# A change to a kernel

A Trainium2 kernel in raw Bass. Each change is traced through the code before it is run; then its result is given, and at the end why.

## The inputs

From the reference program:

~~~python
D_MODEL = 1024
BATCH = 1
SEQ = 512
DEPTH = 2
HEAD_DIM = 64
ROPE_THETA = 10000.0
EPS = 1e-6
N_MIXERS = 2
DIL_GROUPS = ((128, 1), (512, 4), (2048, 16))
N_DIL_GROUPS = len(DIL_GROUPS)
DIL_HEADS = D_MODEL // HEAD_DIM
DIL_WIDTH = DIL_HEADS * HEAD_DIM
DIL_IN = 3 * N_DIL_GROUPS * DIL_WIDTH + DIL_WIDTH
DIFF_HEADS = D_MODEL // HEAD_DIM // 2
DIFF_QK_DIM = HEAD_DIM
DIFF_V_DIM = 2 * HEAD_DIM
DIFF_WIDTH = DIFF_HEADS * DIFF_V_DIM
DIFF_QK_WIDTH = 2 * DIFF_HEADS * DIFF_QK_DIM
DIFF_IN = 2 * DIFF_QK_WIDTH + 2 * DIFF_WIDTH
Q_BLOCK = 128
N_DIL_LAYERS = (DEPTH + 1) // 2
N_DIFF_LAYERS = DEPTH // 2
MEM_LEN = 256
MIX_WIDTH = D_MODEL
ML_HEADS = 4
ML_WIDTH = MIX_WIDTH // 2
ML_HD = ML_WIDTH // ML_HEADS
ML_CHUNK = 64
RG_WIDTH = MIX_WIDTH - ML_WIDTH
RG_BLOCKS = 4
RG_BW = RG_WIDTH // RG_BLOCKS
RG_CONV = 4
RG_C = 8.0
IN_COLS = 4 * ML_WIDTH + 2 * ML_HEADS + 2 * RG_WIDTH
SW_HEADS = 16
SW_KV_HEADS = 4
SW_HD = D_MODEL // SW_HEADS
SW_WINDOW = 128
X_HEADS = 4
def setup_inputs(seed=0):
    out = dict(first_inputs(seed))
    for name, value in second_inputs(seed + 1).items():
        if name != "x":
            out[name + "_2"] = value
    return out
def setup_inputs(seed=0):
    import zlib
    import numpy as np
    out = dict(_drawn_inputs(seed))
    spreads = {}
    factors = {'diff_lambda_q2': 3.062,
     'diff_lambda_k2': 8.0,
     'ev_conv_b_2': 3.679,
     'ev_rg_ba_2': 8.0,
     'ev_rg_bx_2': 8.0,
     'od_sinks_2': 3.437,
     'g_mix_post_2': 4.487,
     'g_x_pre_2': 4.908,
     'g_x_post_2': 4.224,
     'g_mem_2': 3.17,
     'g_ff_pre_2': 4.633,
     'g_ff_post_2': 4.893}
    for name, (base, spread) in spreads.items():
        noise = np.random.default_rng([zlib.crc32(name.encode()), seed]).standard_normal(out[name].shape)
        drawn = base * np.exp(spread * noise) if base else spread * noise
        out[name] = __import__('jax').numpy.asarray(drawn.astype(out[name].dtype))
    for name, factor in factors.items():
        out[name] = (out[name] * factor).astype(out[name].dtype)
    return out
~~~

## The kernel

This version passes the check below. Parts that the changes do not touch are left out, as marked.

~~~python
import math
from contextlib import ExitStack
import numpy as np
import concourse.bass as bass
from concourse import mybir
F32 = mybir.dt.float32
F32R = mybir.dt.float32r
BF16 = mybir.dt.bfloat16
I32 = mybir.dt.int32
ALU = mybir.AluOpType
ACT = mybir.ActivationFunctionType
AX = mybir.AxisListType.X
S = 512
# ... lines 14 to 51 left out
def build(nc, x, mem, positions, tiles, cols, post, consts, masks, maskd_in, rgw, out, upto="all"):
    ctx = ExitStack()
    with ctx:
# ... lines 55 to 59 left out
        F = sb("F", [P, KT, S])
# ... lines 61 to 86 left out
        PS = ctx.enter_context(nc.psum_tensor("PS", [P, 8, 512], F32))
# ... lines 88 to 118 left out
        uh_ready = sem("uh_ready")
        u_ready = sem("u_ready")
# ... lines 121 to 148 left out
        class Count:
            def __init__(self):
                self.n = {}
            def get(self, key):
                return self.n.get(key, 0)
            def add(self, key, k=1):
                self.n[key] = self.n.get(key, 0) + k
# ... lines 156 to 169 left out
        LIN = {"dil": 0, "diff": 80, "ev": 112, "x0": 137, "sw": 153, "x1": 165}
# ... lines 171 to 217 left out
        def sraw(a): return wk(512 * (a % 2))
# ... lines 219 to 222 left out
        def sq_(t): return wk(3072 + 512 * t)
# ... lines 224 to 268 left out
        def early(heads):
            first = [(0, t, k) for k in range(heads) for t in range(3)] + [(0, 3, k) for k in range(heads)]
            return first + [(0, t, k) for k in range(heads, 7) for t in range(TT)]
        SW_EARLY = [(0, t, k) for k in range(6) for t in (2, 0, 1)] + [(0, 3, k) for k in range(6)]
        SW_EARLY += [(0, t, 6) for t in range(TT)] + [(1, 2, 0), (1, 2, 1)] + [(0, t, 7) for t in range(TT)]
        EV_EARLY = [(0, t, k) for k in range(7) for t in range(TT)] + [(1, 2, k) for k in range(6)]
        EV_EARLY += [(0, t, 7) for t in range(TT)]
        DIL_EARLY = early(7) + [(1, 0, 0), (1, 0, 1)] + [(0, t, 7) for t in range(TT)]
        DIFF_EARLY = [(0, t, k) for k in range(2) for t in range(2)] + [(0, 2, 0), (0, 2, 1)] + early(6)[6:15]
        DIFF_EARLY += [(0, 3, k) for k in range(4)] + [(0, t, 5) for t in range(3)] + [(0, 3, 4), (0, 3, 5)]
        DIFF_EARLY += [(1, 0, k) for k in range(4)] + [(0, t, 6) for t in range(TT)]
        DIFF_EARLY += [(1, 0, 4), (1, 0, 5)] + [(0, t, 7) for t in range(TT)]
        def fo_bank(p): return (OB, TB1)[p]
        def o_bank(k): return (OB, XB)[k % 2]
        def sw_bank(k): return SB0 if k >= 24 else (SB0, 0)[k % 2]
        xn = wk(8192, 4096).rearrange("p (t n) -> p t n", t=TT)
        Y0 = {"x0": 20, "sw": 36, "x1": 44}
        FF_Y0 = [0, 64]
        block = ctx.enter_context(nc.Block())
        @block.sync
        def _(sp):
            def load(n, s, again=True):
                src = tiles[n] if isinstance(n, int) else tiles[bass.ds(n, 1)].rearrange("a p n -> (a p) n")
                for h in range(2):
                    hc = slice(512 * h, 512 * h + 512)
                    if again:
                        sp.wait_ge(lo_ready, n * 2 + (h - 3))
                    sp.dma_start(raw[:, s, hc], src[:, hc]).then_inc(loaded[s][h], 16)
            sp.dma_start(colv[:, :], cols).then_inc(consts_in, 16)
            for t in range(TT):
                sp.dma_start(H[:, t, :], x[t * P:(t + 1) * P, :]).then_inc(x_in[t], 16)
                if t == 0:
                    sp.dma_start(cst[:, :], consts).then_inc(consts_in, 16)
            for s in range(2):
                load(s, s, again=False)
            sp.dma_start(maskn[:, :], masks).then_inc(masks_in, 16)
            sp.dma_start(maskd[:, :], maskd_in.bitcast(BF16)).then_inc(masks_in, 16)
            sp.dma_start(pos[:, :], positions.partition_broadcast(P)).then_inc(masks_in, 16)
            sp.dma_start(rgw_sb[:, :, :], rgw).then_inc(masks_in, 16)
            def swap_halves(src, a, evac):
                sp.wait_ge(lin_evac, evac)
                for at in range(0, P, 32):
                    to = at ^ 32
                    sp.dma_start(swp(a)[to:to + 32, :], src[at:at + 32, :]).then_inc(halves_swapped[a % 2], 16)
            for n in range(2, 5):
                load(n, n % 2)
            with sp.Fori(0, HP) as i:
                for j in range(10):
                    load(i * 10 + (j + 5), (j + 5) % 2)
                    if j < 6:
                        swap_halves(draw(j), j, i * 10 + (j + 1))
            for n in range(N_D + 5, BASE["diff"] + 5):
                load(n, n % 2)
            with sp.Fori(0, HP) as i:
                for j in range(4):
                    n = i * 4 + (BASE["diff"] + j + 5)
                    load(n, (BASE["diff"] + j + 5) % 2)
                    if j < 2:
                        swap_halves(fraw(j), j, i * 4 + (LIN["diff"] + j + 1))
            def loads(first, end):
                with sp.Fori(0, (end - first) // 2) as i:
                    for s in range(2):
                        load(i * 2 + (first + s), (first + s) % 2)
                if (end - first) % 2:
                    load(end - 1, (end - 1) % 2)
            if on("sw"):
                loads(BASE["diff_out"] + 5, BASE["sw"] + 5)
                for m in range(12):
                    load(BASE["sw"] + m + 5, (BASE["sw"] + m + 5) % 2)
                    if m in (2, 3):
                        sp.wait_ge(aux_taken, AUX["sw"] + m - 1)
                        for at in (0, 64):
                            sp.dma_start(skm(m - 2)[64 - at:128 - at, :], skp(m - 2)[at:at + 64, :])\
                                .then_inc(keys_mirrored[m - 2], 16)
                    else:
                        swap_halves(sraw(m), m, LIN["sw"] + m + 1)
                loads(BASE["sw"] + 17, n_tiles)
            else:
                loads(BASE["diff_out"] + 5, n_tiles)
            sp.wait_ge(out_done, 16 * TT)
        @block.gpsimd
        def _(pool):
            def rest(n, slot, s, weights=None):
                for h in range(2):
                    hc = slice(512 * h, 512 * h + 512)
                    pool.wait_ge(hi_ready, n * 2 + (h + 1))
                    if weights is not None and h == 0:
                        pool.wait_ge(probs_ready, weights)
                    nc.gpsimd.tensor_tensor(w_of(wl, slot)[:, hc], raw[:, s, hc], w_of(wh, slot)[:, hc].bitcast(F32),
                                            ALU.subtract).then_inc(lo_ready, 1)
            with pool.Fori(0, N_D // D_TILES) as i:
                for j in range(D_TILES):
                    rest(i * D_TILES + j, j % D_RING, j % 2)
            def rests(first, end):
                turns = (end - first) // G_RING
                if turns:
                    with pool.Fori(0, turns) as i:
                        for j in range(G_RING):
                            rest(i * G_RING + (first + j), slot_of(first + j), (first + j) % 2)
                for n in range(first + turns * G_RING, end):
                    rest(n, slot_of(n), n % 2)
            if on("sw"):
                in_units = BASE["sw"] + 9
                rests(N_D, in_units)
                for t in range(7):
                    n = in_units + t
                    rest(n, slot_of(n), n % 2, weights=UNIT["sw"] + 4 * t + 4)
                rests(in_units + 7, n_tiles)
            else:
                rests(N_D, n_tiles)
        @block.tensor
        def _(pe):
            c = Count()
            def three(out, hi_w, lo_w, hi_x, lo_x, start, stop, w_is_lhs=True):
                for m, (w, v) in enumerate(((hi_w, hi_x), (hi_w, lo_x), (lo_w, hi_x))):
                    a, b = (w, v) if w_is_lhs else (v, w)
                    last = nc.tensor.matmul(out, a, b, start=start and m == 0, stop=stop and m == 2)
                return last
            def feature_tile(n, slot, bank, lin, width=S, first_u=None, taken=lin_evac, leaves=False, at=0):
                wait(pe, taken, lin - 1)
                for k in range(KT):
                    if k % 4 == 0:
                        pe.wait_ge(lo_ready, n * 2 + (k // 4 + 1))
                    if first_u is not None:
                        pe.wait_ge(u_ready, first_u + max(k, 2) + 1)
                    ks = slice(k * P, (k + 1) * P)
                    last = three(PS[:, bank, 0:width], w_of(wh, slot)[:, ks], w_of(wl, slot)[:, ks],
                                 uh[:, k, at:at + width], ul[:, k, at:at + width], k == 0, k == KT - 1)
                    if leaves and k < KT - 1:
                        last.then_inc(rows_read, 1)
                last.then_inc(tile_used, 1)
            def norm_transposes(nt):
                for t in range(nt):
                    pe.wait_ge(xn_ready, c.add("xn"))
                    for k in range(KT):
                        last = nc.tensor.transpose(PS[:, k, t * P:(t + 1) * P], xn[:, t, k * P:(k + 1) * P], ident)
                        if t == nt - 1:
                            last.then_inc(tr_ready, 1)
                return 8 * (c.add("u") - 1)
            def half_transposes(half, banks=PLAIN):
                for t in range(2):
                    pe.wait_ge(xn_ready, c.add("xn"))
                    for k in (0, 2, 1, 3, 4, 6, 5, 7):
                        last = nc.tensor.transpose(half_ps(half, k, banks)[:, t * P:(t + 1) * P],
                                                   xn[:, 2 * half + t, k * P:(k + 1) * P], ident)
                        if t == 1 and k % 4 >= 2:
                            last.then_inc(tr_ready, 1)
                return 8 * (c.add("u") - 1)
            def half_tiles(n, half, u0, banks, parts=[(m, 0, KT) for m in range(4)]):
                cs = slice(256 * half, 256 * half + 256)
                for m, k0, k1 in parts:
                    slot = slot_of(n + m)
                    for k in range(k0, k1):
                        if half == 0 and k % 4 == 0:
                            pe.wait_ge(lo_ready, (n + m) * 2 + k // 4 + 1)
                        if m == 0:
                            pe.wait_ge(u_ready, u0 + max(k, 2) + 1)
                        ks = slice(k * P, (k + 1) * P)
                        last = three(PS[:, banks[m], cs], w_of(wh, slot)[:, ks], w_of(wl, slot)[:, ks],
                                     uh[:, k, cs], ul[:, k, cs], k == 0, k == KT - 1)
                    if half:
                        last.then_inc(tile_used, 1)
            def first_tiles(n, u0, taken=y_copied, evacuated=None, banks=PLAIN):
                half_tiles(n, 0, u0, banks, [(0, 0, KT), (1, 0, KT), (2, 0, KT), (3, 0, 4)])
                pe.wait_ge(taken, c.get("out") if evacuated is None else evacuated)
                u1 = half_transposes(1, banks)
                half_tiles(n, 0, u0, banks, [(3, 4, KT)])
                half_tiles(n, 1, u1, banks)
            def scores(U, parts, ahead=1):
                wait(pe, max_ready, U + 1 - ahead)
                for o, q, k, first, last in parts:
                    ins = nc.tensor.matmul(o, q, k, start=first, stop=last)
                ins.then_inc(scores_ready, 1)
            def transposes(U, ps, srcs, ahead=1):
                wait(pe, pt_ready, U + 1 - ahead)
                pe.wait_ge(probs_ready, U + 1)
                for n, a in enumerate(srcs):
                    last = nc.tensor.transpose(ps[:, n * P:(n + 1) * P], a, ident)
                last.then_inc(pt_psum, 1)
            def chain(out, pairs):
                for n, (a, b) in enumerate(pairs):
                    last = nc.tensor.matmul(out, a, b, start=n == 0, stop=n == len(pairs) - 1)
                return last
            def tok_block(n, slot0, K, banks, u0=None, free=None, rows=None, t0=0):
                xh, xl = rows or (uh, ul)
                for j in range(K // 2):
                    slot = (slot0 + j) % G_RING
                    for t, b in enumerate(banks):
                        if free is not None and j == 0:
                            wait(pe, y_evac, free(t))
                        for kk in range(2):
                            k = 2 * j + kk
                            if t == 0:
                                pe.wait_ge(lo_ready, n * 2 + (2 * j + kk + 1))
                            if u0 is not None and t == 0:
                                pe.wait_ge(u_ready, u0 + k + 1)
                            ws = slice(kk * 512, kk * 512 + 512)
                            ts = slice((t0 + t) * P, (t0 + t + 1) * P)
                            last = three(PS[:, b, :], w_of(wh, slot)[:, ws], w_of(wl, slot)[:, ws],
                                         xh[:, k, ts], xl[:, k, ts], k == 0, k == K - 1, w_is_lhs=False)
                        if j == K // 2 - 1 and t < len(banks) - 1:
                            last.then_inc(bank_done, 1)
                    last.then_inc(tile_used, 1)
            def last_tokens(n, piece, turn_rows, begun=0, order=FORTH):
                if begun:
                    pieces = [(0, j) for j in range(begun // 2, 3)] + [(1, 0), (1, 1), (1, 2), (0, 3), (1, 3)]
                else:
                    pieces = [(t, j) for t in range(2) for j in range(4)]
                for t, j in pieces:
                    if t == 0:
                        pe.wait_ge(lo_ready, 2 * (n + j + 1))
                    last = piece(order[t], j)
                    if j == 3:
                        last.then_inc(bank_done, 1)
                for at, (t, j) in enumerate(((2, 0), (3, 0), (2, 1), (3, 1), (2, 2), (2, 3), (3, 2), (3, 3))):
                    last = piece(order[t], j)
                    if t == 2 and j == 3:
                        last.then_inc(bank_done, 1)
                        u0 = turn_rows()
                    elif t == 3:
                        last.then_inc(tile_used, 1)
                return u0
            def begin(n, u0, pieces, banks=MOVED):
                for nb, t, k in pieces:
                    at = n + 4 * nb
                    slot, ts, ws = slot_of(at + k // 2), slice(t * P, (t + 1) * P), slice(k % 2 * 512, k % 2 * 512 + 512)
                    if nb or t in (0, 2):
                        pe.wait_ge(lo_ready, 2 * at + k + 1)
                        pe.wait_ge(u_ready, u0 + k + 1)
# ... lines 498 to 501 left out
                    elif nb == 0 and k == KT - 1:
                        ins.then_inc(bank_done, 1)
            def out_projection(name, begun=0, mem=False, free=None):
# ... lines 505 to 519 left out
                def turn_rows():
                    pe.wait_ge(y_copied, c.get("out") - 4)
# ... lines 522 to 525 left out
            def dil_scores(A, ap, n, banks=(SB0, SB1), ahead=1):
                lo, hi = max(n - 1, 0) * P, (n + 1) * P
                heads = [slice(0, 64), slice(64, 128)]
                parts = [(PS[:, banks[h], lo - (n - 1) * P:2 * P],
                          dq(ap, 0)[h64, n * P:hi], dk(ap, 0)[h64, lo:hi], True, True)
                         for h, h64 in enumerate(heads)]
                parts += [(PS[32 * r:32 * r + 32, banks[h], 128 + g * P:128 + g * P + hi // 4],
                           dq(ap, g)[h64, n * P + 32 * r:n * P + 32 * r + 32], dk(ap, g)[h64, r:hi:4], True, True)
                          for g in (1, 2) for r in range(4) for h, h64 in enumerate(heads)]
# ... lines 535 to 543 left out
            def dil_pv(A, ap):
# ... lines 545 to 547 left out
                heads = [slice(0, 64), slice(64, 128)]
                for n in range(TT):
                    for h, h64 in enumerate(heads):
# ... lines 551 to 553 left out
                for n in range(1, TT):
                    for h, h64 in enumerate(heads):
# ... lines 556 to 558 left out
                for g in (1, 2):
                    for r in range(4):
                        for h, h64 in enumerate(heads):
# ... lines 562 to 566 left out
            def dil_stage(L, A, par):
                ap = 1 - par
                for j in range(10):
                    if L is not None:
                        feature_tile(L * 10 + j, j % D_RING, j % 2, L * 10 + j,
                                     first_u=u_dil if isinstance(L, int) and L == 0 and j == 0 else None,
# ... lines 573 to 591 left out
            def dil_last(A, par):
# ... lines 593 to 595 left out
                pe.wait_ge(lin_evac, LIN["diff"])
# ... lines 597 to 648 left out
            def diff_stage(L, A, par):
                ap = 1 - par
                former = A is not None and not (isinstance(A, int) and A == 0)
                for j in range(4):
# ... lines 653 to 655 left out
                    else:
                        feature_tile(L * 4 + (BASE["diff"] + j), (slot_of(BASE["diff"]) + j) % G_RING, j % 2,
                                     L * 4 + (LIN["diff"] + j), leaves=isinstance(L, int) and L == 7 and j == 3)
                    if A is not None and j >= 2:
                        diff_values(A, ap, j - 2)
                    elif former:
# ... lines 662 to 664 left out
                    elif former:
                        diff_transposes(A - 1, par, 3)
                    if A is not None:
                        if j == 0:
                            if isinstance(A, int) and A == 0:
                                pe.wait_ge(lin_evac, LIN["diff"] + 4)
                            pe.wait_ge(aux_taken, A * 3 + (AUX["diff"] + 2))
                        diff_scores(A, ap, j)
                    if j == 3:
                        pe.wait_ge(lin_evac, L * 4 + (LIN["diff"] + 3))
# ... lines 675 to 680 left out
            def diff_last():
                n, u0 = BASE["diff_out"], 8 * (c.add("u") - 1)
                pe.wait_ge(lin_evac, LIN["ev"])
# ... lines 684 to 724 left out
            def attend(name, units, between=None, tiles=None):
# ... lines 726 to 732 left out
                def unit_scores(n):
# ... lines 734 to 737 left out
                    if units[n].get("keys") is not None:
                        pe.wait_ge(units[n]["keys"], 32)
                    scores(U + n, units[n]["scores"], ahead=1 if n == 0 else units[n].get("ahead", 2))
# ... lines 741 to 762 left out
            if on("ev"):
                b = BASE["ev"]
                def ev_tile(m):
                    if m == 0:
                        first_tiles(b, u_ev, banks=MOVED)
                    elif m >= 4:
                        feature_tile(b + m, slot_of(b + m), m % 2, LIN["ev"] + m, leaves=m == 24)
# ... lines 770 to 776 left out
                def ml_scores(k):
                    h, n = k // 4, k % 4
                    pe.wait_ge(lin_evac, LIN["ev"] + 11 + 4 * h)
# ... lines 780 to 791 left out
                for m in range(25):
# ... lines 793 to 808 left out
                    if m >= 12 and m % 4 == 0:
                        h = m // 4 - 3
                        pe.wait_ge(lin_evac, LIN["ev"] + m)
# ... lines 812 to 824 left out
                pe.wait_ge(lin_evac, LIN["ev"] + 25)
# ... lines 826 to 843 left out
            def cross(l, u0):
                name = f"x{l}"
                b, L0 = BASE[name], LIN[name]
                for m in range(8):
                    feature_tile(b + m, slot_of(b + m), m % 2, L0 + m, width=MEM, at=MEM,
                                 first_u=u0 if m == 0 else None)
                pe.wait_ge(y_copied, c.get("out"))
# ... lines 851 to 934 left out
            if on("sw"):
                b = BASE["sw"]
                first_tiles(b, u_sw, taken=y_evac, evacuated=FF_Y0[0] + 64)
                for m in (4, 5):
                    feature_tile(b + m, slot_of(b + m), m % 2, LIN["sw"] + m)
                    a = m - 2
                    pe.wait_ge(lin_evac, LIN["sw"] + a + 1)
# ... lines 942 to 945 left out
                def quarter(n):
# ... lines 947 to 950 left out
                    if q == 0 and m > 6:
                        pe.wait_ge(lin_evac, LIN["sw"] + m)
# ... lines 953 to 960 left out
                def sw_unit(t, n):
# ... lines 962 to 965 left out
                    return dict(
                        scores=[(PS[:, sw_bank(k) + m, 0:w], sq_(t)[64 * m:64 * m + 64, n * P:(n + 1) * P],
# ... lines 968 to 978 left out
                def between(n):
                    if n < 22:
                        quarter(n + 2)
                        if n == -1:
                            pe.wait_ge(lin_evac, LIN["sw"] + 6)
                        return
                    if n == 22:
                        pe.wait_ge(lin_evac, LIN["sw"] + 12)
# ... lines 987 to 993 left out
        def _(act):
# ... lines 995 to 1014 left out
            def norm_squares(src, nt, first=False, waits=True):
                for t in range(nt) if isinstance(nt, int) else nt:
                    if first:
                        act.wait_ge(x_in[t], 16)
                    elif src is H and waits:
# ... lines 1020 to 1028 left out
            def half_hi(gain, half, banks=PLAIN):
                for k in range(KT):
                    if k % 4 < 2:
                        act.wait_ge(tr_ready, c.add("tr"))
                    else:
                        act.wait_ge(u_ready, c.get("u") + k - 1)
# ... lines 1035 to 1040 left out
            def split_read_rows(k0, k1):
                for k in range(k0, k1):
                    act.wait_ge(rows_read, c.get("rows") + k + 1)
# ... lines 1044 to 1125 left out
            def pt(U, dst, src):
                act.wait_ge(pt_psum, U + 1)
                wait(act, pv_done, U - 1)
                nc.scalar.activation(dst, src, ACT.Copy).then_inc(pt_ready, 1)
            def gate_tile(n, dst, dexp, bank, used_gate, scale=1.0):
                act.wait_ge(tile_used, n + 1)
                wait(act, gate_ready, used_gate)
                nc.scalar.activation(dst, PS[:, bank, :], ACT.Copy, scale=scale)
                nc.scalar.activation(dexp, PS[:, bank, :], ACT.Tanh, scale=0.5)
                nc.scalar.drain().then_inc(lin_evac, 1)
            def take(n, dst, bank, bias=None, width=S):
                act.wait_ge(tile_used, n + 1)
                if bias is None:
                    nc.scalar.activation(dst, PS[:, bank, 0:width], ACT.Copy).then_inc(lin_evac, 1)
                else:
                    nc.scalar.activation(dst, PS[:, bank, 0:width], ACT.Identity, bias=bias).then_inc(lin_evac, 1)
# ... lines 1142 to 1161 left out
            def dil_stage(L, A, par):
                for j in range(10):
# ... lines 1164 to 1173 left out
                    elif j < 9:
# ... lines 1175 to 1220 left out
            def diff_stage(L, A, par):
                ap = 1 - par
                former = A is not None and not (isinstance(A, int) and A == 0)
                for j in range(4):
# ... lines 1225 to 1240 left out
                    elif j == 2:
# ... lines 1242 to 1301 left out
            if on("ev"):
                b = BASE["ev"]
                def ev_tile(m):
# ... lines 1305 to 1308 left out
                    elif m == 4:
                        take(b + m, gif, m % 2, bias=col("b_if"))
                    elif m < 9:
                        take(b + m, F[:, m - 1, :], m % 2)
                    elif m % 4 == 1:
                        take(b + m, eq(m // 4 - 2), m % 2)
                    elif m % 4 == 2:
                        take(b + m, ek(m // 4 - 2), m % 2)
                    elif m % 4 == 3:
# ... lines 1318 to 1335 left out
                def head_hi(p0, p1):
                    for p in range(p0, p1):
                        act.wait_ge(rows_read, c.get("rows") + min(p + 1, KT - 1))
# ... lines 1339 to 1490 left out
            if on("sw"):
                b = BASE["sw"]
                for m in range(6):
# ... lines 1494 to 1497 left out
                    take(b + m, svt(m) if m in (2, 3) else sraw(m), m if m < 4 else m % 2)
# ... lines 1499 to 1507 left out
                def split_heads(k):
                    heads = {20: (0, 1), 21: (1, 3), 22: (3, 4), 23: (4, 5), 26: (5, 6), 30: (6, 7)}.get(k)
                    if heads is None:
                        return
                    act.wait_ge(y_taken, Y0["sw"] + heads[1])
                    for h in range(*heads):
                        act.wait_ge(rows_read, c.get("rows") + h + 1)
                        nc.scalar.activation(uh[:, h, :], F[:, h, :], ACT.Copy).then_inc(uh_ready, 1)
                ex(0)
                for k in range(32):
# ... lines 1518 to 1520 left out
                    if m < 12 and k % 4 == 1:
                        act.wait_ge(aux_taken, AUX["sw"] + m - 1)
                        take(b + m, sraw(m), XB)
# ... lines 1524 to 1539 left out
        def _(dve):
# ... lines 1541 to 1574 left out
            def norm_lo(gain, nt=TT):
                for k in range(KT):
                    dve.wait_ge(uh_ready, c.add("uh"))
                    v.scalar_tensor_tensor(ul[:, k, 0:nt * P], PS[:, k, 0:nt * P], col(gain[0], gain[1] + k),
                                           uh[:, k, 0:nt * P].bitcast(F32), ALU.mult, ALU.subtract)\
                        .then_inc(u_ready, 1)
            def half_lo(gain, half, banks=PLAIN):
                for k in range(KT):
                    dve.wait_ge(uh_ready, c.add("uh"))
                    cs = slice(256 * half, 256 * half + 256)
                    v.scalar_tensor_tensor(ul[:, k, cs], half_ps(half, k, banks), col(gain[0], gain[1] + k),
                                           uh[:, k, cs].bitcast(F32), ALU.mult, ALU.subtract).then_inc(u_ready, 1)
            def last_tokens(scaled, gain, mem_of=None, again=False, banks=PLAIN):
                at = c.get("rms")
# ... lines 1589 to 1610 left out
                half_lo(gain, 1, banks)
            def last_blocks(added, times_gain, gain):
                at = c.get("rms")
                added(0)
                times_gain(0)
                bring(0, at + 1)
                added(1)
                times_gain(1)
                bring(1, at + 3)
                norm_row(H, 0, at + 2)
                norm_row(H, 1, at + 4)
                added(2)
                half_lo(gain, 0)
                added(3)
                times_gain(2)
                bring(2, at + 5)
                times_gain(3)
                bring(3, at + 6)
                norm_row(H, 2, at + 7)
                norm_row(H, 3, at + 8)
                c.add("rms", 8)
                half_lo(gain, 1)
            def split_lo(k0, k1):
                for k in range(k0, k1):
                    dve.wait_ge(uh_ready, c.add("uh"))
                    v.tensor_tensor(ul[:, k, :], F[:, k, :], uh[:, k, :].bitcast(F32), ALU.subtract)\
                        .then_inc(u_ready, 1)
            def bring(t, n_rms, again=False):
                if again:
                    dve.wait_ge(x_in[t], 32)
                dve.wait_ge(rms_ready, n_rms)
                one = slice(t, t + 1)
                inverse(yinv[:, one], yrms[:, one], ynms[:, one], ycor[:, one])
                v.scalar_tensor_tensor(H[:, t, :], Y[:, t, :], yinv[:, one], H[:, t, :], ALU.mult, ALU.add)\
                    .then_inc(h_tile, 1)
            def out_projection(gain, mem_of=None, again=False, begun=False, rows=2):
                banks = out_banks(begun, mem_of is not None)
                if not begun:
                    split_lo(rows, KT)
                if mem_of is not None:
                    norm_rows(xmem, range(2), at=2)
                dve.wait_ge(gain_in, 16 * c.add("gain"))
                c.add("bank", 6)
                def scaled(t, nb=1):
                    dve.wait_ge(y_squared, c.add("ysq"))
                    cols = slice(nb * 512, nb * 512 + 512)
                    v.tensor_tensor(Y[:, t, cols], PS[:, banks[4 * nb + t], :], gB[:, cols], ALU.mult)\
                        .then_inc(y_copied, 1)
                    if nb:
                        step()
                for t in range(TT):
                    scaled(t, 0)
                last_tokens(scaled, gain, mem_of, again, banks)
            def mask_max(U, parts, buffers=2):
                dve.wait_ge(scores_ready, U + 1)
                wait(dve, pt_psum, U + 1 - buffers)
                if not isinstance(U, int):
                    v.memset(dspare, 0.0)
                for sm, ps, mask, scale, out, start in parts:
                    v.tensor_tensor_reduce(sm, ps, mask, -scale, start, ALU.add, ALU.min, out)
                v.drain().then_inc(max_ready, 1)
            def sw_cos(m):
                dve.wait_ge(lin_evac, LIN["sw"] + m + 1)
                v.tensor_tensor(stmp, sraw(m), scos, ALU.mult)
            def sw_turn(dst, m):
                n_swap = 32 + m // 2 + 1 - (m > 3)
                dve.wait_ge(halves_swapped[m % 2], n_swap * 64)
                v.tensor_tensor(dst, swp(m), ssin, ALU.mult)
                step()
                v.tensor_tensor(dst, stmp, dst, ALU.subtract)
                v.drain().then_inc(aux_taken, 1)
            def turn(dst, src, a, n_lin, n_swap, tmp, by_residue=False, between=None):
                def placed(x):
                    return x.rearrange("p (n r i) -> p n i r", n=TT, r=4) if by_residue else x
                def plain(x):
                    return x.rearrange("p (n i r) -> p n i r", n=TT, r=4) if by_residue else x
                dve.wait_ge(lin_evac, n_lin)
                v.tensor_tensor(placed(tmp), plain(src), plain(cosT), ALU.mult)
                if between is not None:
                    between()
                dve.wait_ge(halves_swapped[a % 2], n_swap * 64)
                v.tensor_tensor(placed(dst), plain(swp(a)), plain(sinT), ALU.mult)
                step()
                v.tensor_tensor(dst, tmp, dst, ALU.subtract)
                v.drain().then_inc(aux_taken, 1)
            def silu(dst, g, e, n):
                dve.wait_ge(lin_evac, n)
                v.scalar_tensor_tensor(dst, e, 1.0, g, ALU.add, ALU.mult)
                v.drain().then_inc(gate_ready, 1)
            dve.wait_ge(consts_in, 32)
            v.tensor_tensor(lqk[:, 0:1], col("lq", 0), col("lq", 1), ALU.mult)
            v.tensor_tensor(lqk[:, 1:2], col("lq", 2), col("lq", 3), ALU.mult)
            v.tensor_scalar(tmp16[:, 4:8], col("lam", 0, 4), -1.0, None, ALU.mult)
            step()
            v.tensor_tensor(tmp16[:, 0:4], tmp16[:, 4:8], col("lam", 0, 4), ALU.max)
            v.tensor_scalar(hba, col("ba", 0, 4), 0.5, None, ALU.mult)
            v.tensor_scalar(hbx, col("bx", 0, 4), 0.5, None, ALU.mult)
            v.tensor_scalar(nsink, col("sinks", 0, 16), -1.0, None, ALU.mult)
            v.tensor_scalar(subcol, col("subln"), (1.0 - LAMBDA_INIT) / 2, None, ALU.mult)
            step()
            v.tensor_scalar(tmp16[:, 4:8], tmp16[:, 4:8], 0.0, None, ALU.max)
            v.drain().then_inc(dve_step, 1)
            def setup():
                dve.wait_ge(act_step, 1)
                v.tensor_tensor(tmp16[:, 0:4], tmp16[:, 0:4], tmp16[:, 4:8], ALU.add)
                v.tensor_tensor(neglam, lam2[:, 1:2], lam2[:, 0:1], ALU.subtract)
                step()
                v.tensor_scalar(c8, tmp16[:, 0:4], -8.0, None, ALU.mult)
                v.tensor_scalar(nc8, tmp16[:, 0:4], 8.0, None, ALU.mult)
                v.tensor_scalar(neglam, neglam, -LAMBDA_INIT, None, ALU.add)
                step()
            norm_rows(H)
            norm_lo(("norm_pre", 0))
            def dil_consume(L, a, par):
                if a < 6:
                    turn((dk if a % 2 else dq)(par, a // 2), draw(a), a, L * 10 + (a + 1), L * 3 + (a // 2 + 1), dtmp,
                         by_residue=a % 2 == 0)
                else:
                    dve.wait_ge(aux_ready, L * 3 + (a - 5))
                    v.tensor_copy(dv(par, a - 6).rearrange("p t n -> p (t n)"), PS[:, XB, :]).then_inc(aux_taken, 1)
            def dil_result(A, ap):
                dve.wait_ge(pv_done, A * 4 + 4)
                dst = F[:, A, :] if isinstance(A, int) else \
                    F[:, bass.ds(A, 1), :].rearrange("p a n -> p (a n)")
                v.tensor_tensor(dst.rearrange("p (n i r) -> p n r i", n=TT, r=4),
                                PS[:, OB, :].rearrange("p (n r i) -> p n r i", n=TT, r=4),
                                dgate(ap).rearrange("p (n i r) -> p n r i", n=TT, r=4), ALU.mult).then_inc(y_taken, 1)
            def dil_max(A, n, banks=(SB0, SB1)):
                mask_max(A * 4 + n, [(dsm(n)[:, h, :], PS[:, banks[h], :], maskd[:, 512 * n:512 * n + 512], 0.125,
                                      negmax(n)[:, h:h + 1], BIG) for h in range(2)])
            def dil_weights(A, n):
                dve.wait_ge(exp_ready, A * 4 + (n + 1))
                v.reciprocal(rden, den(n))
                step()
# ... lines 1745 to 1814 left out
            def diff_result(A, p):
                dve.wait_ge(head_tr, A + 1)
                dst = F[:, A, :] if isinstance(A, int) else \
                    F[:, bass.ds(A, 1), :].rearrange("p a n -> p (a n)")
                v.scalar_tensor_tensor(dst, PS[:, TB0, :], subcol, fgate(p), ALU.mult, ALU.mult)
# ... lines 1820 to 1837 left out
            def diff_rotate(L, a, par, between=None):
                turn((fk if a else fq)(par), fraw(a), a, L * 4 + (LIN["diff"] + a + 1), L + 25, ftmp, between=between)
# ... lines 1840 to 1842 left out
            def diff_stage(L, A, par):
                ap = 1 - par
                former = A is not None and not (isinstance(A, int) and A == 0)
                if A is not None:
# ... lines 1847 to 1851 left out
                    silu(fgate(ap), fgraw, fgexp, A * 4 + (LIN["diff"] + 4))
# ... lines 1853 to 1872 left out
            def diff_last():
# ... lines 1874 to 1891 left out
                silu(fgate(1), fgraw, fgexp, 7 * 4 + (LIN["diff"] + 4))
# ... lines 1893 to 1909 left out
            if on("ev"):
                L0 = LIN["ev"]
# ... lines 1912 to 2005 left out
                def head_lo(p0, p1):
                    for p in range(p0, p1):
                        dve.wait_ge(uh_ready, c.add("uh"))
                        v.tensor_tensor(ul[:, p, :], F[:, EV_HEADS[p], :], uh[:, p, :].bitcast(F32), ALU.subtract)\
                            .then_inc(u_ready, 1)
# ... lines 2011 to 2060 left out
            def angles():
# ... lines 2062 to 2064 left out
                for dst, turn, quarter in ((ssin, 0.0, 0.0), (scos, 0.25, math.pi / 2)):
# ... lines 2066 to 2070 left out
                    v.scalar_tensor_tensor(dst, srr, -6.28125, sang, ALU.mult, ALU.add)
                    step()
                    v.scalar_tensor_tensor(dst, srr, -(2 * math.pi - 6.28125), dst, ALU.mult, ALU.add)
                    step()
                    v.tensor_scalar(dst, dst, quarter, math.pi, ALU.add, ALU.min)
                    step()
                    v.tensor_scalar(dst, dst, -math.pi, None, ALU.max)
                v.drain().then_inc(dve_step, 1)
            def cross(l):
# ... lines 2080 to 2096 left out
                def mx(k):
                    mask_max(UNIT[name] + k, [(xsm(k), PS[:, SB0 + k % 2, 0:MEM], maskn[:, 0:MEM], 1.0 / 16,
                                               negmax(k)[:, 0:1], BIG)], buffers=3)
# ... lines 2100 to 2104 left out
                mx(0)
                for k in range(16):
                    if k < 15:
                        mx(k + 1)
# ... lines 2109 to 2122 left out
            def mlp(l):
                name = f"ff{l}"
                b = BASE[name]
                f0, y0, k0 = 32 * l, FF_Y0[l], c.get("bank")
# ... lines 2127 to 2140 left out
                                dve.wait_ge(tile_used, B * 8 + (b + 8 + 2 * nb + 2))
                            ys = YF[:, t, nb * 512:nb * 512 + 512]
                            if first:
                                v.tensor_copy(ys, PS[:, bk, :]).then_inc(y_evac, 1)
                            else:
                                v.tensor_tensor(ys, ys, PS[:, bk, :], ALU.add).then_inc(y_evac, 1)
                    step()
                def added(t):
                    if t < 3:
                        dve.wait_ge(bank_done, k0 + 42 + t + 1)
                    else:
                        dve.wait_ge(tile_used, b + 64)
                    for nb in range(2):
                        ys = YF[:, t, nb * 512:nb * 512 + 512]
                        v.tensor_tensor(ys, ys, PS[:, 2 * t + nb, :], ALU.add).then_inc(y_evac, 1)
                    step()
                def times_gain(t):
                    v.tensor_tensor(Y[:, t, :], YF[:, t, :], gB[:, :], ALU.mult)
                    step()
                for j in range(4):
                    hid(0, j, 0)
                for j in range(4):
                    hid(1, j, 1)
                down(0, first=True)
                with dve.Fori(0, 3) as i:
                    for e in range(2):
                        for j in range(4):
                            hid(i * 2 + (2 + e), j, e)
                        down(i * 2 + (1 + e))
                dve.wait_ge(gain_in, 16 * c.add("gain"))
                if l == 0:
                    last_blocks(added, times_gain, ("g_mix_pre", 8))
                else:
                    at = c.get("rms")
                    for t in range(TT):
                        added(t)
                        times_gain(t)
                        bring(t, at + t + 1)
                c.add("bank", 45)
            if on("x0"):
                cross(0)
            if on("ff0"):
                mlp(0)
            if on("sw"):
                dve.wait_ge(act_step, 5)
                for a in range(5):
                    if a in (2, 3):
                        dve.wait_ge(aux_ready, READY["sw"] + a - 1)
                        v.tensor_copy(sv[:, :, (a - 2) * P:(a - 1) * P],
                                      PS[:, SV0 + a, :].rearrange("p (t n) -> p t n", t=TT)).then_inc(aux_taken, 1)
                    else:
                        sw_cos(a)
                        sw_turn(skp(a) if a < 2 else sq_(a - 4), a)
                def mx(k):
                    w = P if k % 4 == 0 else 2 * P
                    s0 = 2 * (k // 4)
                    mask_max(UNIT["sw"] + k, [(ssm(k)[:, m, 0:w], PS[:, sw_bank(k) + m, 0:w], maskn[:, 768 - w:768],
                                               0.125, negmax(k)[:, m:m + 1], nsink[:, s0 + m:s0 + m + 1])
                                              for m in range(2)], buffers=3)
                def result(t):
                    dve.wait_ge(pv_done, UNIT["sw"] + 4 * t + 4)
                    v.tensor_copy(F[:, t, :], PS[:, OB, :]).then_inc(y_taken, 1)
                sw_cos(5)
                sw_turn(sq_(1), 5)
                mx(0)
                for k in range(32):
                    if k < 31:
                        mx(k + 1)
                    w = P if k % 4 == 0 else 2 * P
                    dve.wait_ge(exp_ready, UNIT["sw"] + k + 1)
                    v.tensor_tensor(rdn(k), den(k), sinkx(k), ALU.add)
                    step()
                    v.reciprocal(rdn(k), rdn(k))
                    step()
                    for m in range(2):
                        v.tensor_scalar(ssm(k)[:, m, 0:w], ssm(k)[:, m, 0:w], rdn(k)[:, m:m + 1], None, ALU.mult)
                    v.drain().then_inc(probs_ready, 1)
                    if k % 4 == 0 and 4 <= k <= 24:
                        sw_cos(5 + k // 4)
                    if k >= 4 and k % 4 == 1:
                        result(k // 4 - 1)
                    if k % 4 == 1 and 5 <= k <= 25:
                        sw_turn(sq_(1 + k // 4), 5 + k // 4)
                    heads = {21: (0, 1), 22: (1, 2), 23: (2, 3), 26: (3, 4), 27: (4, 5), 28: (5, 6), 30: (6, 7)}.get(k)
                    if heads is not None:
                        split_lo(*heads)
                result(7)
                v.drain()
                split_lo(7, KT)
            if on("sw_out"):
                out_projection(("g_mem", 8), 1, begun=True)
            if on("x1"):
                cross(1)
            if on("ff1"):
                mlp(1)
def tile_list():
    out = []
    def feat(w, at, dup=None):
        out.append(("f", w, at, dup))
    def tok(w, row, at):
        out.append(("t", w, row, at))
    def toks(w, rows=range(4)):
        for nb in range(2):
            for j in rows:
                tok(w, 256 * j, 512 * nb)
    for h in range(HP):
        for g in range(3):
            feat("dil_w_in", g * 1024 + h * P)
            feat("dil_w_in", 3072 + g * 1024 + h * P)
        for g in range(3):
            feat("dil_w_in", 6144 + g * 1024 + h * P)
        feat("dil_w_in", 9216 + h * P)
    toks("dil_w_out")
    for h in range(HP):
        for q in range(4):
            feat("diff_w_in", q * 1024 + h * P)
    toks("diff_w_out")
    for m in range(4):
        feat("ev_w_in", 2056 + P * m)
    feat("ev_w_in", 2048, 2052)
    for m in range(4, 8):
        feat("ev_w_in", 2056 + P * m)
    for h in range(4):
        for g in range(4):
            feat("ev_w_in", 512 * g + P * h)
    toks("ev_w_out", [EV_HEADS[2 * j] // 2 for j in range(4)])
    def cross(l):
        for m in range(8):
            feat(("w_xkv", l), P * m)
        for nb in range(2):
            for j in range(4):
                tok(("w_xkv", l), 256 * j, 1024 + 512 * nb)
        for m in range(8):
            feat(("w_xq", l), P * m)
        toks(("w_xo", l))
    def mlp(l):
        def up(f):
            for j in range(4):
                feat(("w_ff1", l), 512 * f + P * j)
        def down(f):
            for nb in range(2):
                for j in range(2):
                    tok(("w_ff2", l), 512 * f + 256 * j, 512 * nb)
        up(0)
        for f in range(FF_BLOCKS):
            if f + 1 < FF_BLOCKS:
                up(f + 1)
# ... lines 2288 to 2377 left out
~~~

## The check

Each version is built for the chip and then run in the instruction-level simulator with its race detector on. The run must end, and the outputs must be finite and agree with the reference within bounds. A version can fail by a data race, a semaphore race, a deadlock, NaN or inf, wrong values, a read of memory that it has not written, or a refusal by the build. The simulator fills memory that was never written with NaN and refuses most reads of bytes that still belong to an earlier tile. The race detector takes semaphore waits and drains, with what follows from them, as order. Queue order serves between TensorE's matmuls and transposes, except in the row-tile case below; on another engine it does not order a compute instruction's write after an earlier compute instruction's read, whatever the distance. It also counts as data races, when nothing orders them, two engines on one PSUM bank and 32-partition quadrant, reads included; two matmuls from different row tiles of one tiling mode into one bank and quadrant; and two Pool instructions in which different Q7 cores both read or both write the same 16 partitions, the cores being counted from each operand's start partition. A wait on an engine's compute instruction covers its earlier compute instructions. Most reads of SBUF or PSUM bytes last written under another tensor's name are refused, padding included.

## Change 1, to the kernel above

~~~diff
--- before.py
+++ after.py
@@ -390,7 +390,7 @@
                     if k % 4 == 0:
                         pe.wait_ge(lo_ready, n * 2 + (k // 4 + 1))
                     if first_u is not None:
-                        pe.wait_ge(u_ready, first_u + max(k, 2) + 1)
+                        pe.wait_ge(u_ready, first_u + k + 1)
                     ks = slice(k * P, (k + 1) * P)
                     last = three(PS[:, bank, 0:width], w_of(wh, slot)[:, ks], w_of(wl, slot)[:, ks],
                                  uh[:, k, at:at + width], ul[:, k, at:at + width], k == 0, k == KT - 1)
@@ -422,7 +422,7 @@
                         if half == 0 and k % 4 == 0:
                             pe.wait_ge(lo_ready, (n + m) * 2 + k // 4 + 1)
                         if m == 0:
-                            pe.wait_ge(u_ready, u0 + max(k, 2) + 1)
+                            pe.wait_ge(u_ready, u0 + k + 1)
                         ks = slice(k * P, (k + 1) * P)
                         last = three(PS[:, banks[m], cs], w_of(wh, slot)[:, ks], w_of(wl, slot)[:, ks],
                                      uh[:, k, cs], ul[:, k, cs], k == 0, k == KT - 1)
~~~

### Trace

1. Hunk 1, `feature_tile`: the `u_ready` wait becomes `first_u + k + 1`. This lowers the threshold for k = 0 from first_u+3 to first_u+1 and for k = 1 from first_u+3 to first_u+2. It gates matmuls into `PS[:, bank, 0:width]`. Hunk 2, `half_tiles`: the same lowering for m = 0, gating matmuls into `PS[:, banks[0], cs]`. From k = 2 on, nothing changes in either hunk. No buffer, shape or increment changes.

2. Are the operands still ready? `norm_lo` and `half_lo` increment `u_ready` once per k, after writing `ul[:, k]`, and they first wait on `uh_ready`, so `uh[:, k]` is written too. The value u0+k+1 means rows 0..k are done. The matmul of k reads `uh[:, k]` and `ul[:, k]` only. Operand data is therefore covered at u0+1 and u0+2, which leaves the PSUM bank being written as the thing the old maximum could have protected.

3. Hunk 1 in the dilated stage, L = 0, j = 0: the bank is 0. `norm_transposes` places feature k at `PS[:, k, t * P:(t + 1) * P]`, one whole bank per k. `norm_lo` k = 0 reads bank 0 and then raises `u_ready` to first_u+1. Later k read banks 1 to 7. The activation engine's read of bank 0 comes before `uh_ready`, which the vector read waited for. At first_u+1 bank 0 has no reader left. Tile j = 1 writes bank 1, and the tensor queue reaches it after the k = 7 wait of j = 0 at first_u+8. This use closes.

4. Hunk 1 in `cross`: m = 0 writes bank 0, with `at=MEM`, so it reads columns 256 to 511. Which bank the preceding transposes used depends on left-out lines, so no judgement is made here.

5. Hunk 2 needs the layout of `half_ps`, whose definition is left out. The printed waits show the pairing. `half_transposes` issues k in the order `(0, 2, 1, 3, 4, 6, 5, 7)` and increments `tr_ready` only at t = 1 with `k % 4 >= 2`: after 2, 3, 6 and 7, four increments per half. `half_hi` waits on `tr_ready` only for `k % 4 < 2`, thus at 0, 1, 4 and 5. So k = 0 may be read only once k = 2 is also transposed, and k = 1 only after k = 3.

6. For the other k, `half_hi` has `act.wait_ge(u_ready, c.get("u") + k - 1)`. For k = 2 that is base+1: the activation engine reads k = 2 only after the vector engine has finished k = 0. For k = 3 it is base+2. This is the guard required if k = 0 and k = 2 share one bank, and 1 and 3 another: the Trainium skill's PSUM page says that two engines touching one bank and quadrant together collide, read against read included and at disjoint columns too. Eight blocks of 256 fp32 columns also fill four banks, two per bank.

7. Does m = 0 of half 0 write the bank shared by k = 0 and 2? `first_tiles` gives the same `banks` list to both functions; half 0 tiles go to `banks[0..3]`, and half 1 is transposed while those partial sums are still live, so half 1 needs other banks. Half 0's transposes are then likely in the first four, k = 0 and 2 in `banks[0]`. The old bound u0+3 is precisely "k = 2 consumed", agreeing with this placement.

8. Run by hand for half 0, m = 0. The vector engine finishes k = 0: `u_ready` = u0+1. Two engines are released at the same value: the activation engine to read k = 2 from `banks[0]`, and the tensor engine to write k = 0 to `PS[:, banks[0], 0:256]`. Neither waits for the other. At u0+2 the k = 1 matmuls write there as well. The vector engine's `half_lo` of k = 2 reads that bank later, raising u0+3 only when done. Before the change u0+3 came ahead of any matmul; now nothing orders the writes against either read.

9. Other m close: m = 1 to 3 come after m = 0's k = 7 wait at u0+8. Half 1's first matmul writes `banks[0]`, whose half 0 readers are long done.

10. No wait is circular, since the thresholds only fall, so a hang is not expected. Overwritten transposes could also give wrong values, but the unordered bank access is reported first, in the `ev` and `sw` first tiles. The forecast is a data race on the PSUM bank between tensor writes and the k = 2 reads.

Verdict before the run: it fails with a data race (chance of passing: 5 in 100).

### Result

The version failed with a data race.

~~~text
PsumBankConflict: PSUM bank conflict (core 0): PE WRITE(PS) and the earlier Activation READ(PS) both use PSUM bank 0, partitions 0-31, and nothing orders them: the earlier instruction is Activation instruction #425 and engine PE is only synchronized with Activation instructions through #423.
Prior Instruction I-13774 : ACT Activation wait:S[u_ready]>=17 out=[dt.float32r@uh_set+1024:[[4096, 128], [1, 256]]] in=[dt.float32@PS_set+256:[[4096, 128], [1, 256]], 0, dt.float32@colv_set+10:[[136, 128], [1, 1]], 0] func=ActivationFunctionType.Identity  update:S[uh_ready]++1
Current Instruction I-4104 :  PE Matmult wait:S[u_ready]>=17 out=[dt.float32@PS_set:[[4096, 128], [1, 256]]] in=[dt.float32r@uh_set:[[4096, 128], [1, 256]], dt.float32r@wh_set:[[4096, 128], [1, 128]]] start_tensor_calc=True stop_tensor_calc=False tile_size=(128, 128) tile_position=(0, 0) 
~~~

## Trying a fix

Step 8 found it: bank 0's PE write, released at `u_ready`>=17, is unordered with Activation #425 reading k = 2 at `PS_set+256`. Half 0 needs u0+3; half 1 does not. `cross` likely has the slip too: its transposes likely use bank 0, freed at `y_copied` out-4.

~~~diff
--- before.py
+++ after.py
@@ -391,5 +391,5 @@
                         pe.wait_ge(lo_ready, n * 2 + (k // 4 + 1))
                     if first_u is not None:
-                        pe.wait_ge(u_ready, first_u + k + 1)
+                        pe.wait_ge(u_ready, first_u + (max(k, 2) if at else k) + 1)
                     ks = slice(k * P, (k + 1) * P)
                     last = three(PS[:, bank, 0:width], w_of(wh, slot)[:, ks], w_of(wl, slot)[:, ks],
@@ -423,5 +423,5 @@
                             pe.wait_ge(lo_ready, (n + m) * 2 + k // 4 + 1)
                         if m == 0:
-                            pe.wait_ge(u_ready, u0 + k + 1)
+                            pe.wait_ge(u_ready, u0 + (k if half else max(k, 2)) + 1)
                         ks = slice(k * P, (k + 1) * P)
                         last = three(PS[:, banks[m], cs], w_of(wh, slot)[:, ks], w_of(wl, slot)[:, ks],
~~~

Half 0 and the `at=MEM` tile of `cross` again start after k = 2 is consumed. The lowered thresholds stay for half 1, whose transposes must avoid the banks of half 0's live products, and for the dilated tile, with one bank per k. No count changes. The remaining risk is a left-out `feature_tile` call with `first_u`, `at` zero and paired banks, or an unexpected `half_ps` layout; both look unlikely. Chance of passing: 87 in 100.

The patched version passed the check.

The run confirms that the guard of half 0 removes the race; the patched version was not run on a chip. This is a cure that gives up the earlier start for half 0 and for `cross`, and keeps it for half 1 and the dilated tile. The guard in `cross`, its banks and the `y_copied` point rest on left-out lines, as does the half 1 layout. No run tested the `at` hunk alone, so its need is not proven.

## Why change 1 failed

The deciding rule is in the check and in the Trainium skill's PSUM page: two engines may not access one bank and quadrant together, even at disjoint columns. Before the change, `max(k, 2)` held the first matmul until the vector engine had finished k = 2, and that pass had itself waited on `uh_ready` from the activation. That page measures a hardware error on trn2 and mostly wrong data for a colliding reader, so a chip run would go wrong when the accesses overlap.

The trace in hindsight. Steps 7 and 8 decided it, and the message confirms them: both instructions wait for the same value of `u_ready`.

Step 10 has two false statements. "Overwritten transposes could also give wrong values": until u0+8 only columns 0 to 255 of `banks[0]` are written, and k = 2 lies in columns 256 to 511, so nothing unread is overwritten; the harm is the collision. "in the `ev` and `sw` first tiles": the message has u0 = 16, the third group of eight. The dilated and diff inputs and the rows of `diff_last` take four groups, so `ev` starts at 32 or later; the reported site is likely the diff input tiles, whose call is left out.

Step 4 made no judgement on `cross`, and the runs do not settle it: the patched version guards it again, and no run had that hunk alone.

To carry over. When a wait on an operand counter is lowered to just the operand needed, check which reads and writes by other engines in the destination's PSUM bank, in the quadrants written and other columns included, the old higher value had also waited out.
